# A change to a kernel

A Trainium2 kernel in Tile for eight cores. Each change is traced through the code before it is run; then its result is given, and at the end why.

## The inputs

From the reference program:

~~~python
D_MODEL = 1024
BATCH = 1
SEQ = 512
DEPTH = 2
N_MIXERS = 2
N_SSD = (DEPTH + 1) // 2
N_GMLP = DEPTH // 2
SSD_EXPAND = 2
SSD_INNER = SSD_EXPAND * D_MODEL
SSD_HEADDIM = 64
SSD_HEADS = SSD_INNER // SSD_HEADDIM
SSD_GROUPS = 8
SSD_STATE = 128
SSD_CONV_DIM = SSD_INNER + 2 * SSD_GROUPS * SSD_STATE
SSD_IN_DIM = 2 * SSD_INNER + 2 * SSD_GROUPS * SSD_STATE + SSD_HEADS
CONV_K = 4
CHUNK = 128
DT_MIN = 0.001
DT_MAX = 0.1
GMLP_INNER = 2 * D_MODEL
GMLP_GROUPS = 16
GMLP_GROUP_DIM = GMLP_INNER // GMLP_GROUPS
GMLP_CHUNK = 128
FFN_DIM = int(math.ceil((8 * D_MODEL / 3) / 256) * 256)
PLE_DIM = 256
RMS_EPS = 1e-6
LN_EPS = 1e-5
kernel_name = 'hybrid_ssd_gmlp_trunk'
_first_inputs = setup_float32
_narrow_inputs = setup_float32
~~~

The reference program's inputs, by name, type and shape, before any split over the cores:

~~~text
x: bfloat16 [1, 512, 1024]
p: bfloat16 [2, 1, 512, 256]
norm_mix: bfloat16 [2, 1024]
norm_ffn: bfloat16 [2, 1024]
ssd_w_in: bfloat16 [1, 1024, 6176]
ssd_conv_w: bfloat16 [1, 4, 4096]
ssd_conv_b: bfloat16 [1, 4096]
ssd_dt_bias: bfloat16 [1, 32]
ssd_a_log: bfloat16 [1, 32]
ssd_d: bfloat16 [1, 32]
ssd_norm_w: bfloat16 [1, 2048]
ssd_w_out: bfloat16 [1, 2048, 1024]
gmlp_w_in: bfloat16 [1, 1024, 4096]
gmlp_b_in: bfloat16 [1, 4096]
gmlp_ln_w: bfloat16 [1, 2048]
gmlp_ln_b: bfloat16 [1, 2048]
gmlp_w_s: bfloat16 [1, 16, 128, 128]
gmlp_b_s: bfloat16 [1, 16, 128]
gmlp_w_out: bfloat16 [1, 2048, 1024]
ffn_w_gate: bfloat16 [2, 1024, 2816]
ffn_w_up: bfloat16 [2, 1024, 2816]
ffn_w_down: bfloat16 [2, 2816, 1024]
ple_w_proj: bfloat16 [2, 256, 1024]
ple_norm: bfloat16 [2, 1024]
ple_gate_norm: bfloat16 [2, 1024]
ple_w_gate: bfloat16 [2, 1024, 1024]
final_norm: bfloat16 [1024]
~~~

## The kernel

This version passes the check below. Parts that the changes do not touch are left out, as marked.

~~~python
from concourse import mybir
import concourse.bass as bass
BF = mybir.dt.bfloat16
HF = mybir.dt.float16
F32 = mybir.dt.float32
ALU = mybir.AluOpType
ACT = mybir.ActivationFunctionType
# ... lines 8 to 14 stand in the diff
        "ssd_a_log": (None, W8),
        "ssd_d": (None, W8),
        "ssd_norm_w": (None, W8),
        "ssd_w_out": (None, W8, None),
        "gmlp_ln_w": (None, W8),
# ... lines 20 to 22 left out
        "gmlp_w_out": (None, W8, None),
        "ffn_w_gate": (None, None, W8),
        "ffn_w_up": (None, None, W8),
        "ffn_w_down": (None, W8, None),
    }
def kernel(tc, ins, outs):
# ... lines 29 to 35 stand in the diff
            earlier.ins.name,
            mybir.DependencyInfo(mybir.DependencyClass.Sync, mybir.DependencyReason.DATA),
            reason="issue order",
# ... lines 39 to 55 stand in the diff
            return pools[-1].tile(shape, dt, name=name)
        def et(shape, dt=BF, name=None):
            return ep.tile(shape, dt, name=name)
        def pt(shape, dt=F32, tag="a", name="pa"):
            return ps.tile(shape, dt, tag=tag, name=name, bufs={"a": 4, "t": 2, "s": 2}[tag])
        xr = et([128, 4, 1024], name="xr")
# ... lines 62 to 64 left out
        S.dma_start(out=vr0[:], in_=r2(ins["norm_mix"][0:1, :]))
        nc.sync.dma_start(out=xr[:, 0:2, :], in_=xin[:, 0:2, :])
        onesf = ct([128, 128], name="onesf")
# ... lines 68 to 70 left out
        ident = ct([128, 128], name="ident")
        P.affine_select(out=ident[:], in_=onesf[:], pattern=[[-1, 128]], compare_op=ALU.is_equal, fill=0.0, base=0, channel_multiplier=1)
        w_in = ins["ssd_w_in"][0]
        pid = nc.sync.partition_id()
# ... lines 75 to 87 left out
        P.dma_start(out=hv[:, 0, :], in_=ins["ssd_dt_bias"][0:1, :].to_broadcast((128, 4)))
        P.dma_start(out=hv[:, 1, :], in_=ins["ssd_a_log"][0:1, :].to_broadcast((128, 4)))
        vr1 = ct([22, 128], name="vr1")
# ... lines 91 to 93 left out
        P.dma_start(out=vr1[8:12, :], in_=cw[:, bass.ds(gpid * 128 + 2048, 128)])
        P.dma_start(out=vr1[12:16, :], in_=cw[:, bass.ds(gpid * 128 + 3072, 128)])
        P.dma_start(out=vr1[16:18, :], in_=r2(ins["ssd_conv_b"][:, bass.ds(gpid * 256, 256)]))
        P.dma_start(out=vr1[18:19, :], in_=ins["ssd_conv_b"][:, bass.ds(gpid * 128 + 2048, 128)])
        P.dma_start(out=vr1[19:20, :], in_=ins["ssd_conv_b"][:, bass.ds(gpid * 128 + 3072, 128)])
        P.dma_start(out=vr1[20:22, :], in_=r2(ins["ssd_norm_w"]))
        P.dma_start(out=hv[:, 2, :], in_=ins["ssd_d"][0:1, :].to_broadcast((128, 4)))
        tri = ct([128, 128], name="tri")
        P.affine_select(out=tri[:], in_=onesf[:], pattern=[[1, 128]], compare_op=ALU.is_ge, fill=0.0, base=0, channel_multiplier=-1)
        stri = ct([128, 128], name="stri")
        P.affine_select(out=stri[:], in_=onesf[:], pattern=[[-1, 128]], compare_op=ALU.is_gt, fill=0.0, base=0, channel_multiplier=1)
        mhalf = ct([128, 64], F32, name="mhalf")
        V.memset(mhalf[:], -0.5)
        def rsqrt(dst, src):
            p, n = src.shape
            P.tensor_tensor(dst, src, mhalf[0:p, 0:n], ALU.pow)
        xo = et([64, 1024], name="xo")
        po = et([64, 2, 256], name="po")
        vr2 = ct([68, 128], name="vr2")
        def late_rows():
            for j in range(4):
                P.dma_start(out=xo[16 * j : 16 * j + 16, :], in_=ins["x"][0][bass.ds(gpid * 16 + 128 * j, 16), :])
            P.dma_start(out=vr2[0:8, :], in_=r2(ins["norm_mix"][1:2, :]))
            P.dma_start(out=vr2[8:24, :], in_=r2(ins["norm_ffn"]))
            P.dma_start(out=vr2[24:40, :], in_=r2(ins["ple_norm"]))
            P.dma_start(out=vr2[40:56, :], in_=r2(ins["ple_gate_norm"]))
            P.dma_start(out=vr2[56:64, :], in_=ins["final_norm"][:].rearrange("(k c) -> k c", c=128))
            P.dma_start(out=vr2[64:66, :], in_=r2(ins["gmlp_b_in"][:, bass.ds(gpid * 256, 256)]))
            P.dma_start(out=vr2[66:68, :], in_=r2(ins["gmlp_ln_w"]))
            for j in range(4):
                P.dma_start(out=po[16 * j : 16 * j + 16, :, :], in_=ins["p"][:, 0, bass.ds(gpid * 16 + 128 * j, 16), :].rearrange("l t d -> t l d"))
        wo = et([128, 2, 1024], name="wo")
        nc.sync.dma_start(out=wo[:], in_=ins["ssd_w_out"][0].rearrange("(m p) c -> p m c", p=128))
        wg, wu, wd, wpg, wpp = [], [], [], [], []
        def load_ffn(l):
            g = ct([128, 8, 352], name=f"wg{l}")
            d1 = nc.sync.dma_start(out=g[:], in_=ins["ffn_w_gate"][l].rearrange("(k p) c -> p k c", p=128))
            u = ct([128, 8, 352], name=f"wu{l}")
            nc.sync.dma_start(out=u[:], in_=ins["ffn_w_up"][l].rearrange("(k p) c -> p k c", p=128))
            d = ct([128, 3, 1024], name=f"wd{l}")
            nc.sync.dma_start(out=d[:, 0:2, :], in_=ins["ffn_w_down"][l][0:256, :].rearrange("(k p) c -> p k c", p=128))
            nc.sync.dma_start(out=d[0:96, 2, :], in_=ins["ffn_w_down"][l][256:352, :])
            wg.append(g), wu.append(u), wd.append(d)
        def load_ple(l):
            pp = ct([128, 2, 1024], name=f"wpp{l}")
            nc.sync.dma_start(out=pp[:], in_=ins["ple_w_proj"][l].rearrange("(k p) c -> p k c", p=128))
            pg = ct([128, 8, 1024], name=f"wpg{l}")
            for q in range(2):
                nc.sync.dma_start(out=pg[:, 4 * q : 4 * q + 4, :], in_=ins["ple_w_gate"][l].rearrange("(k p) c -> p k c", p=128)[:, 4 * q : 4 * q + 4, :])
            wpp.append(pp), wpg.append(pg)
        load_ffn(0)
        load_ple(0)
        wgi = ct([128, 8, 512], name="wgi")
        gin = ins["gmlp_w_in"][0]
        nc.sync.dma_start(out=wgi[:, :, 256:512], in_=gin[:, bass.ds(pid * 256 + 2048, 256)].rearrange("(k p) c -> p k c", p=128))
        nc.sync.dma_start(out=wgi[:, :, 0:256], in_=gin[:, bass.ds(pid * 256, 256)].rearrange("(k p) c -> p k c", p=128))
        wsn = ct([128, 2, 128], name="wsn")
        nc.sync.dma_start(out=wsn[:], in_=ins["gmlp_w_s"][0].rearrange("g t s -> t g s"))
        bvv = ct([1, 256], name="bvv")
        nc.sync.dma_start(out=bvv[:], in_=ins["gmlp_b_in"][:, bass.ds(pid * 256 + 2048, 256)])
        bsr = ct([1, 2, 128], name="bsr")
        nc.sync.dma_start(out=bsr[:], in_=ins["gmlp_b_s"][:])
        lnbr = ct([1, 256], name="lnbr")
        nc.sync.dma_start(out=lnbr[:], in_=ins["gmlp_ln_b"][:])
        wgo = ct([128, 2, 1024], name="wgo")
        nc.sync.dma_start(out=wgo[:], in_=ins["gmlp_w_out"][0].rearrange("(m p) c -> p m c", p=128))
# ... lines 160 to 175 stand in the diff
            sems = list(cc.sems)
            def send(dst, src, **kw):
                sem = sems.pop(0)
                inc = cc.remote_dma_broadcast_einops(dst, src, remote_sem=sem, **kw)
                cc.wait_inc(sem, inc, acquire=[dst])
            pwm = pt([128, 256], F32, "s", "pss")
            for i in range(14):
# ... lines 183 to 187 left out
            vec1 = ct([128, 22], F32, name="vec1")
            vec = ct([128, 68], F32, name="vec")
            nmix = [nm0[:], vec[:, 0:8]]
            nffn = [vec[:, 8:16], vec[:, 16:24]]
            nple = [vec[:, 24:32], vec[:, 32:40]]
            nplg = [vec[:, 40:48], vec[:, 48:56]]
            nfin = vec[:, 56:64]
            def vecs(dst, src):
                n = dst.shape[1]
                pv = pt([128, n], BF, "t", "pt")
                T.transpose(pv[:], src[:], ident[0:n, 0:n])
                V.tensor_copy(dst[:], pv[:])
            identf = ct([128, 128], F32, name="identf")
# ... lines 201 to 203 left out
            hnT = et([128, 8, 512], HF, name="hnT")
            pre = et([128, 4, 515], HF, name="pre")
            V.memset(pre[:, :, 0:3], 0.0)
            rsb = et([128, 512], F32, name="rsb")
            ssx = ct([128, 4], F32, name="ssx")
            rsx = ct([128, 4], F32, name="rsx")
            def x_half(q):
                for j in (2 * q, 2 * q + 1):
                    sqx = wk.tile([128, 1024], BF, name="sqx")
                    if j % 2 == 0:
# ... lines 214 to 219 stand in the diff
                pb = pt([128, 256], F32, "s", "pss")
# ... lines 221 to 246 stand in the diff
                        ident[:].rearrange("p (h c) -> p h c", c=64),
                        hv[:, 2, 2 * m : 2 * m + 2].unsqueeze(2).to_broadcast((128, 2, 64)),
                        ALU.mult,
                    )
            dt = ct([128, 4, 4], F32, name="dt")
            dab = ct([128, 4, 4], name="dab")
            sm = ct([128, 4, 12], F32, name="sm")
            Lm = et([128, 4, 512], name="Lm")
            bc4 = lambda a: a.unsqueeze(1).to_broadcast((128, 2, 4))
            def decay(q):
                sl = slice(2 * q, 2 * q + 2)
                pd = pt([128, 2, 4], F32, "s", "pss")
                for jj in range(2):
# ... lines 260 to 265 stand in the diff
                V.tensor_tensor(v[:], v[:], bc4(hv[:, 0, :]), ALU.add)
                V.scalar_tensor_tensor(na[:], v[:], -1.0, v[:], ALU.mult, ALU.min)
                S.activation(na[:], na[:], ACT.Exp)
# ... lines 269 to 280 stand in the diff
                    V.tensor_tensor(
                        rh[:],
                        tri[:].unsqueeze(1).to_broadcast((128, 4, 128)),
# ... lines 284 to 292 stand in the diff
            h = ct([128, 8, 64], F32, name="h")
            pT = ct([128, 4, 64], name="pT")
            def own_rows():
                px = pt([128, 8, 64], BF, "t", "pt")
                for o in range(8):
                    T.transpose(px[:, o, :], xo[:, 128 * o : 128 * o + 128], ident[0:64, 0:64])
                V.tensor_copy(h[:], px[:])
                px = pt([128, 4, 64], BF, "t", "pt")
                for l in range(2):
                    for k in range(2):
                        T.transpose(px[:, 2 * l + k, :], po[:, l, 128 * k : 128 * k + 128], ident[0:64, 0:64])
                V.tensor_copy(pT[:], px[:])
            xbc = et([128, 4, 512], HF, name="xbc")
# ... lines 306 to 319 stand in the diff
                    pp = pt([128, N])
# ... lines 321 to 332 stand in the diff
                cs = slice(128 * j, 128 * j + 128)
                B, C = xbc[:, 2, cs], xbc[:, 3, cs]
                ptk = pt([128, 384], HF, "t", "pt")
                for c in range(3):
                    T.transpose(ptk[:, 128 * c : 128 * c + 128], xbc[:, c, cs], identh[:])
                pcb = pt([128, 128], F32, "s", "pss")
                T.matmul(pcb[:], B, C, start=True, stop=True)
                cbm = wk.tile([128, 128], BF, name="cbm")
                V.tensor_tensor(cbm[:], pcb[:], tri[:], ALU.mult)
                wm = wk.tile([128, 4, 128], BF, name="wm")
                V.tensor_tensor(wm[:], Lm[:, j, :].rearrange("p (h l) -> p h l", l=128), cbm[:].unsqueeze(1).to_broadcast((128, 4, 128)), ALU.mult)
                xd = wk.tile([128, 256], BF, name="xd")
                V.tensor_tensor(h4(xd[:]), h4(ptk[:, 0:256]), hb(dt[:, j, :]), ALU.mult)
                xe = wk.tile([128, 256], BF, name="xe")
# ... lines 347 to 352 stand in the diff
                    for hh in (2 * m, 2 * m + 1):
                        T.matmul(py[:, 64 * hh : 64 * hh + 64], wm[:, hh, :], xd[:, 64 * hh : 64 * hh + 64], start=False, stop=True, skip_group_check=True)
                if j > 0:
                    pyo = pt([128, 256])
                    T.matmul(pyo[:], C, st[:, j, :], start=True, stop=True)
                if j < 3:
                    pst = pt([128, 256])
                    T.matmul(pst[:], bt[:], xe[:], start=True, stop=True)
                    if j == 0:
                        V.tensor_copy(st[:, 1, :], pst[:])
                    else:
# ... lines 364 to 369 stand in the diff
                    V.tensor_tensor(h4(y1[:]), h4(pyo[:]), hb(sm[:, j, 0:4]), ALU.mult)
                    V.tensor_tensor(y1[:], y1[:], py[:], ALU.add)
                    V.tensor_tensor(g[:], y1[:], sz[:, j, :], ALU.mult)
                else:
                    V.tensor_tensor(g[:], py[:], sz[:, j, :], ALU.mult)
                gs = wk.tile([128, 256], BF, name="gs")
                ss = wk.tile([128, 1], F32, name="gss")
                S.activation(gs[:], g[:], ACT.Square, accum_out=ss[:])
                V.tensor_scalar(ss[:], ss[:], 1.0 / 256, 1e-5, ALU.mult, ALU.add)
# ... lines 379 to 417 stand in the diff
                    T.matmul(pn[:], sq[:, o, :], onesf[:, 0:1], start=o == 0, stop=o == 7)
                rs = wk.tile([nt, 1], F32, name="nrs")
# ... lines 420 to 461 stand in the diff
                for o in range(8):
                    for k in range(2):
# ... lines 464 to 504 stand in the diff
                rws = wk.tile([1, 2, 2, 128], BF, name="rws")
                rwf = wk.tile([1, 2, 128], F32, name="rwf")
# ... lines 507 to 512 stand in the diff
                    T.matmul(pc[:, g, :], lnbr[:, gs], rws[:, 0, g, :], start=True, stop=False)
# ... lines 514 to 586 stand in the diff
                    pf = pt([16, 512])
                    for o in range(4):
                        T.matmul(pf[:, 128 * o : 128 * o + 128], hw[:, 4 * i + o, :], identf[:], start=True, stop=True)
                    if i:
                        S.activation(ot[:, 512:1024], pf[:], ACT.Copy, scale=rs[:])
                    else:
# ... lines 593 to 653 stand in the diff
~~~

## The check

Each version is built for the chip and then run in the instruction-level simulator with its race detector on. The run must end, and the outputs must be finite and agree with the reference within bounds. A version can fail by a data race, a semaphore race, a deadlock, NaN or inf, wrong values, a read of memory that it has not written, or a refusal by the build. The simulator fills memory that was never written with NaN and refuses most reads of bytes that still belong to an earlier tile. Tile gives a tile its slot at its first write; tiles of one tag take their slots in the order in which the code first writes them, while other ready work may be reordered; a deadlock over slots is found when the kernel is built.

## Change 1, to the kernel above

~~~diff
--- before.py
+++ after.py
@@ -8,7 +8,35 @@
 AX = mybir.AxisListType
 G = [list(range(8))]
 W8 = ("core_a", "core_b", "hbm")
-PARTS = [(0, 1), (1, 1), (2, 1), (3, 1)]
+NP = 4
+SSD_TILES = ("sqx", "rh", "dtv", "dtn", "cbm", "wm", "xd", "xe", "bt", "sd", "g", "y1", "gs", "gss", "gn")
+class Steps:
+    def __init__(self):
+        self.now, self.live, self.done = 0.0, [], {}
+    def add(self, gen, prio):
+        self.live.append([gen, prio, self.now, None])
+    def fire(self, name, lat=0.0):
+        self.done[name] = self.now + lat
+    def run(self):
+        while self.live:
+            for th in self.live:
+                if th[3] is not None and th[3] in self.done:
+                    th[2], th[3] = max(th[2], self.done[th[3]]), None
+            free = [th for th in self.live if th[3] is None]
+            self.now = max(self.now, min(th[2] for th in free))
+            th = min((th for th in free if th[2] <= self.now), key=lambda th: (th[1], th[2]))
+            try:
+                r = next(th[0])
+            except StopIteration:
+                self.live.remove(th)
+                continue
+            if isinstance(r, str):
+                th[3] = r
+                continue
+            self.now += r[0]
+            th[2] = self.now + r[1]
+            if len(r) > 2:
+                th[1] = r[2]
 def input_shard_spec():
     return {
         "ssd_dt_bias": (None, W8),
@@ -29,7 +57,6 @@
     nc = tc.nc
     V, S, P, T = nc.vector, nc.scalar, nc.gpsimd, nc.tensor
     out = outs[0]
-    NP = len(PARTS)
     def dep(later, earlier):
         tc.add_manual_dep(
             later.ins,
@@ -39,17 +66,17 @@
         )
     with (
         tc.sbuf_pool(name="const", bufs=1) as cp,
-        tc.sbuf_pool(name="common", bufs=2) as common,
+        tc.sbuf_pool(name="common", bufs=3) as common,
         tc.psum_pool(name="ps", bufs=1) as ps,
     ):
         pools = [cp]
+        late_cm = []
         tmp_cm = tc.sbuf_pool(name="tmp0", bufs=2)
-        tmps = [tmp_cm.__enter__()]
+        tmp0 = tmp_cm.__enter__()
         class wk:
             @staticmethod
             def tile(shape, dt, name):
-                pool = common if name in ("a2s", "nsq", "nhw", "nrs", "hns") else tmps[-1]
-                return pool.tile(shape, dt, name=name)
+                return (tmp0 if name in SSD_TILES else common).tile(shape, dt, name=name)
         early_cm = tc.sbuf_pool(name="early", bufs=1)
         ep = early_cm.__enter__()
         def ct(shape, dt=BF, name=None):
@@ -160,16 +187,15 @@
         a2a_d, ag_d, st_d, fin_d = {}, {}, {}, {}
         shared = []
         fin = ct([64, 8, 1024], name="fin")
-        for q, (j0, nj) in enumerate(PARTS):
-            nt = 16 * nj
+        for q in range(NP):
             for s in range(4):
                 if s < 2:
-                    a2a_d[s, q] = ct([128, 8, 8 * nt], HF if s == 0 else BF, name=f"a2a{s}_{q}")
-                    ag_d[s, q] = ct([128, 8, 8, nt], HF, name=f"ag{s}_{q}")
+                    a2a_d[s, q] = ct([128, 8, 128], HF if s == 0 else BF, name=f"a2a{s}_{q}")
+                    ag_d[s, q] = ct([128, 8, 8, 16], HF, name=f"ag{s}_{q}")
                     shared += [a2a_d[s, q][:], ag_d[s, q][:]]
                 else:
                     a2a_d[s, q], ag_d[s, q] = a2a_d[1, q], ag_d[s - 2, q]
-            st_d[q] = ct([128, 8, nj, 6], F32, name=f"st{q}")
+            st_d[q] = ct([128, 8, 6], F32, name=f"st{q}")
             fin_d[q] = fin[16 * q : 16 * q + 16]
             shared += [st_d[q][:], fin_d[q]]
         with tc.collective(replica_groups=G, shared_outs=shared, sems=9 * NP) as cc:
@@ -214,6 +240,21 @@
                         S.activation(sqx[:], xr[:, j, :], ACT.Square, accum_out=ssx[:, j : j + 1])
                     else:
                         V.scalar_tensor_tensor(sqx[:], xr[:, j, :], 1.0, xr[:, j, :], ALU.mult, ALU.mult, accum_out=ssx[:, j : j + 1])
+                for k2 in range(4):
+                    px = pt([128, 2, 256], BF, "t", "pt")
+                    for kk in range(2):
+                        k = 2 * k2 + kk
+                        for jj in range(2):
+                            T.transpose(px[:, kk, 128 * jj : 128 * jj + 128], xr[:, 2 * q + jj, 128 * k : 128 * k + 128], ident[:])
+                    yield 0.26, 0
+                    for kk in range(2):
+                        k = 2 * k2 + kk
+                        dst = hnT[:, k, 256 * q : 256 * q + 256]
+                        if kk == 0:
+                            V.tensor_scalar(dst, px[:, kk, :], nmix[0][:, k : k + 1], None, ALU.mult)
+                        else:
+                            S.activation(dst, px[:, kk, :], ACT.Copy, scale=nmix[0][:, k : k + 1])
+            def x_rs(q):
                 sl = slice(2 * q, 2 * q + 2)
                 V.tensor_scalar(rsx[:, sl], ssx[:, sl], 1.0 / 1024, 1e-6, ALU.mult, ALU.add)
                 rsqrt(rsx[:, sl], rsx[:, sl])
@@ -221,26 +262,17 @@
                 for jj in range(2):
                     T.matmul(pb[:, 128 * jj : 128 * jj + 128], rsx[:, 2 * q + jj : 2 * q + jj + 1].to_broadcast((128, 128)), identf[:], start=True, stop=True)
                 S.copy(rsb[:, 256 * q : 256 * q + 256], pb[:])
-                for k2 in range(4):
-                    px = pt([128, 2, 256], BF, "t", "pt")
-                    for kk in range(2):
-                        k = 2 * k2 + kk
-                        for jj in range(2):
-                            T.transpose(px[:, kk, 128 * jj : 128 * jj + 128], xr[:, 2 * q + jj, 128 * k : 128 * k + 128], ident[:])
-                    for kk in range(2):
-                        k = 2 * k2 + kk
-                        dst = hnT[:, k, 256 * q : 256 * q + 256]
-                        if kk == 0:
-                            V.tensor_scalar(dst, px[:, kk, :], nmix[0][:, k : k + 1], None, ALU.mult)
-                        else:
-                            S.activation(dst, px[:, kk, :], ACT.Copy, scale=nmix[0][:, k : k + 1])
             dg = et([128, 4, 4, 128], HF, name="dg")
             dD = et([128, 2, 128], HF, name="dD")
             aneg = ct([128, 4], F32, name="aneg")
             def conv_setup():
                 for c in range(4):
-                    for t in range(4):
-                        P.tensor_scalar(dg[:, c, t, :], ident[:], vec1[:, 4 * c + t : 4 * c + t + 1], None, ALU.mult)
+                    (P if c % 2 else V).tensor_tensor(
+                        dg[:, c, :, :],
+                        ident[:].unsqueeze(1).to_broadcast((128, 4, 128)),
+                        vec1[:, 4 * c : 4 * c + 4].unsqueeze(2).to_broadcast((128, 4, 128)),
+                        ALU.mult,
+                    )
                 for m in range(2):
                     P.tensor_tensor(
                         dD[:, m, :].rearrange("p (h c) -> p h c", c=64),
@@ -260,6 +292,7 @@
                     j = 2 * q + jj
                     for k in range(8):
                         T.matmul(pd[:, jj, :], hnT[:, k, 128 * j : 128 * j + 128], wdt[:, k, :], start=k == 0, stop=k == 7)
+                x_rs(q)
                 v = wk.tile([128, 2, 4], F32, name="dtv")
                 na = wk.tile([128, 2, 4], F32, name="dtn")
                 V.tensor_tensor(v[:], pd[:], rsx[:, sl].unsqueeze(2).to_broadcast((128, 2, 4)), ALU.mult)
@@ -269,12 +302,14 @@
                 S.activation(na[:], na[:], ACT.Ln, bias=1.0)
                 V.scalar_tensor_tensor(dt[:, sl, :], v[:], 0.0, na[:], ALU.max, ALU.add)
                 V.tensor_tensor(dab[:, sl, :], dt[:, sl, :], bc4(aneg[:]), ALU.mult)
+                yield 0.6, 3.2
                 pm = pt([128, 2, 12], F32, "s", "pss")
                 for jj in range(2):
                     j = 2 * q + jj
                     for i, mt in enumerate((tri, stri, onesf)):
                         T.matmul(pm[:, jj, 4 * i : 4 * i + 4], mt[:], dab[:, j, :], start=True, stop=True)
                 S.activation(sm[:, sl, :], pm[:], ACT.Exp)
+                rhs = []
                 for jj in range(2):
                     j = 2 * q + jj
                     rh = wk.tile([128, 4, 128], BF, name="rh")
@@ -284,9 +319,14 @@
                         dab[:, j, :].unsqueeze(2).to_broadcast((128, 4, 128)),
                         ALU.mult,
                     )
+                    rhs.append(rh)
+                yield 0.15, 0.9
+                for jj in range(2):
                     pl = pt([128, 512])
-                    T.matmul(pl[:], stri[:], rh[:], start=True, stop=True)
-                    S.activation(Lm[:, j, :], pl[:], ACT.Exp)
+                    T.matmul(pl[:], stri[:], rhs[jj][:], start=True, stop=True)
+                    S.activation(Lm[:, 2 * q + jj, :], pl[:], ACT.Exp)
+                    yield 0.27, 0.3
+                E.fire(f"decay{q}", 0.6)
             def aneg_setup():
                 S.activation(aneg[:], hv[:, 1, :], ACT.Exp)
                 V.tensor_scalar(aneg[:], aneg[:], -1.0, None, ALU.mult)
@@ -306,14 +346,15 @@
             sz = et([128, 4, 256], F32, name="sz")
             yT = et([128, 2, 512], HF, name="yT")
             st = et([128, 5, 256], name="st")
-            def in_xbc(q):
+            def in_xbc(q, cs):
                 t0, N = 256 * q, 256
-                for c in range(4):
+                for c in cs:
                     w = (wx[:, :, 0:128], wx[:, :, 128:256], wb[:], wc[:])[c]
                     pp = pt([128, N])
                     for k in range(8):
                         T.matmul(pp[:], w[:, k, :], hnT[:, k, t0 : t0 + N], start=k == 0, stop=k == 7)
                     V.tensor_tensor(pre[:, c, 3 + t0 : 3 + t0 + N], pp[:], rsb[:, t0 : t0 + N], ALU.mult)
+                    yield 1.05, 0
             def conv(q):
                 t0, N = 256 * q, 256
                 for c in range(4):
@@ -321,12 +362,14 @@
                     for t in range(4):
                         T.matmul(pp[:], dg[:, c, t, :], pre[:, c, t0 + t : t0 + t + N], start=t == 0, stop=t == 3)
                     S.activation(xbc[:, c, t0 : t0 + N], pp[:], ACT.Silu, bias=vec1[:, 16 + c : 17 + c])
+                    yield 0.53, 0
             def in_z(q):
                 for j in (2 * q, 2 * q + 1):
                     pp = pt([128, 256])
                     for k in range(8):
                         T.matmul(pp[:], hnT[:, k, 128 * j : 128 * j + 128], wz[:, k, :], start=k == 0, stop=k == 7)
                     S.activation(sz[:, j, :], pp[:], ACT.Silu, scale=rsx[:, j : j + 1])
+                    yield 1.05, 0
             hb = lambda a: a.unsqueeze(2).to_broadcast((128, 4, 64))
             h4 = lambda a: a.rearrange("p (h c) -> p h c", c=64)
             def ssd_chunk(j):
@@ -347,6 +390,9 @@
                 P.tensor_tensor(h4(xe[:]), h4(xd[:]), hb(sm[:, j, 4:8]), ALU.mult)
                 bt = wk.tile([128, 128], BF, name="bt")
                 S.copy(bt[:], ptk[:, 256:384])
+                yield 0.35, 1.7
+                if j > 0:
+                    yield f"st{j}"
                 py = pt([128, 256])
                 for m in range(2):
                     T.matmul(py[:, 128 * m : 128 * m + 128], xbc[:, m, cs], dD[:, m, :], start=True, stop=False, skip_group_check=True)
@@ -364,6 +410,7 @@
                         sd = wk.tile([128, 256], F32, name="sd")
                         P.tensor_tensor(h4(sd[:]), h4(st[:, j, :]), hb(sm[:, j, 8:12]), ALU.mult)
                         V.tensor_tensor(st[:, j + 1, :], sd[:], pst[:], ALU.add)
+                    E.fire(f"st{j + 1}", 1.2)
                 g = wk.tile([128, 256], F32, name="g")
                 if j > 0:
                     y1 = wk.tile([128, 256], F32, name="y1")
@@ -379,39 +426,43 @@
                 rsqrt(ss[:], ss[:])
                 gn = wk.tile([128, 256], HF, name="gn")
                 V.tensor_scalar(gn[:], g[:], ss[:], None, ALU.mult)
+                yield 0.65, 3.4
                 pg = pt([128, 2, 128], HF, "t", "pt")
                 for m in range(2):
                     T.transpose(pg[:, m, :], gn[:, 128 * m : 128 * m + 128], identh[:])
                 for m in range(2):
                     V.tensor_scalar(yT[:, m, cs], pg[:, m, :], vec1[:, 20 + m : 21 + m], None, ALU.mult)
+                yield 0.13, 0.7
             def partial_send(s, q, rows, movs):
-                j0, nj = PARTS[q]
-                nt, N = 16 * nj, 128 * nj
-                src = wk.tile([128, 8, 8, nt], HF if s == 0 else BF, "a2s")
-                per = 512 // N
-                for o2 in range(8 // per):
-                    pp = pt([128, per, N])
-                    for oo in range(per):
-                        o = per * o2 + oo
+                src = wk.tile([128, 8, 8, 16], HF if s == 0 else BF, "a2s")
+                for o2 in range(2):
+                    pp = pt([128, 4, 128])
+                    for oo in range(4):
+                        o = 4 * o2 + oo
                         for i, (w, mv) in enumerate(zip(rows, movs)):
                             T.matmul(pp[:, oo, :], w[:, 128 * o : 128 * o + 128], mv, start=i == 0, stop=i == len(movs) - 1)
-                    dst = src[:, :, per * o2 : per * o2 + per, :].rearrange("p s o t -> p o s t")
-                    sv = pp[:].rearrange("p o (s t) -> p o s t", t=nt)
+                    dst = src[:, :, 4 * o2 : 4 * o2 + 4, :].rearrange("p s o t -> p o s t")
+                    sv = pp[:].rearrange("p o (s t) -> p o s t", t=16)
                     if o2 % 2:
                         S.copy(dst, sv)
                     else:
                         V.tensor_copy(dst, sv)
+                    if o2 == 0:
+                        yield 0.265 * len(movs), 0
                 send(a2a_d[s, q][:], src[:].rearrange("p s o t -> p s (o t)"), rearrange="R p S f -> S p R f")
+                yield 0.265 * len(movs), 3.6, q / 10
             def rows_of(q):
-                j0, nj = PARTS[q]
-                return h[:, :, 16 * j0 : 16 * (j0 + nj)]
+                return h[:, :, 16 * q : 16 * q + 16]
             def reduce_rows(s, q):
-                nt = 16 * PARTS[q][1]
-                pp = pt([128, 8, nt])
+                pp = pt([128, 8, 16])
                 for r in range(8):
                     T.matmul(pp[:].rearrange("p o t -> p (o t)"), ident[:], a2a_d[s, q][:, r, :], start=r == 0, stop=r == 7)
                 hr = rows_of(q)
                 V.tensor_tensor(hr, hr, pp[:], ALU.add)
+            def square_rows(q):
+                sq = wk.tile([128, 8, 16], BF, name="nsq")
+                S.activation(sq[:], rows_of(q), ACT.Square)
+                return sq
             def token_rs(sq, nt):
                 pn = pt([nt, 1], F32, "s", "pss")
                 for o in range(8):
@@ -420,42 +471,39 @@
                 V.tensor_scalar(rs[:], pn[:], 1.0 / 1024, 1e-6, ALU.mult, ALU.add)
                 rsqrt(rs[:], rs[:])
                 return rs
-            def token_rstd(sq, nt):
-                rs = token_rs(sq, nt)
+            def spread(rs, nt):
                 pb = pt([128, nt], F32, "s", "pss")
                 T.matmul(pb[:], rs[:].to_broadcast((nt, 128)), identf[0:nt, 0:nt], start=True, stop=True)
                 return pb
-            def norm_rows(q, w, name):
-                nt = 16 * PARTS[q][1]
+            def norm_send(s, q, w):
                 hr = rows_of(q)
-                sq = wk.tile([128, 8, nt], BF, name="nsq")
-                S.activation(sq[:], hr, ACT.Square)
-                hw = wk.tile([128, 8, nt], F32, name="nhw")
-                P.tensor_tensor(hw[:], hr, w.unsqueeze(2).to_broadcast((128, 8, nt)), ALU.mult)
-                rs = token_rstd(sq, nt)
-                hn = wk.tile([128, 8, nt], HF, name=name)
-                V.tensor_tensor(hn[:], hw[:], rs[:].unsqueeze(1).to_broadcast((128, 8, nt)), ALU.mult)
-                return hn
-            def norm_send(s, q, w):
-                hn = norm_rows(q, w, "hns")
-                d = ag_d[s, q]
-                send(d[:].rearrange("p r o t -> p r (o t)"), hn[:].rearrange("p o t -> p (o t)"), repeat="R p f -> S p R f")
+                sq = square_rows(q)
+                hw = wk.tile([128, 8, 16], F32, name="nhw")
+                P.tensor_tensor(hw[:], hr, w.unsqueeze(2).to_broadcast((128, 8, 16)), ALU.mult)
+                yield 0.1, 1.0
+                rs = token_rs(sq, 16)
+                yield 0.25, 1.2
+                pb = spread(rs, 16)
+                hn = wk.tile([128, 8, 16], HF, name="hns")
+                V.tensor_tensor(hn[:], hw[:], pb[:].unsqueeze(1).to_broadcast((128, 8, 16)), ALU.mult)
+                send(ag_d[s, q][:].rearrange("p r o t -> p r (o t)"), hn[:].rearrange("p o t -> p (o t)"), repeat="R p f -> S p R f")
+                yield 0.1, 2.6, 2 + s + q / 10
             def ffn(l, s_in, s_out, q):
-                nt, N = 16 * PARTS[q][1], 128 * PARTS[q][1]
                 d = ag_d[s_in, q]
-                mid = wk.tile([128, 3, N], BF, name="mid")
+                mid = wk.tile([128, 3, 128], BF, name="mid")
                 for t in range(3):
                     M = 128 if t < 2 else 96
-                    pgu = pt([128, 2, N])
+                    pgu = pt([128, 2, 128])
                     for i, w in enumerate((wg[l], wu[l])):
                         for k in range(8):
                             T.matmul(pgu[:M, i, :], w[:, k, 128 * t : 128 * t + M], d[:, :, k, :], start=k == 0, stop=k == 7)
-                    sg = wk.tile([128, N], F32, name="sg")
+                    sg = wk.tile([128, 128], F32, name="sg")
                     S.activation(sg[:M, :], pgu[:M, 0, :], ACT.Silu)
                     V.tensor_tensor(mid[:M, t, :], sg[:M, :], pgu[:M, 1, :], ALU.mult)
+                    yield 1.05, 0.9 if t == 2 else 0
                 rows = [wd[l][:, 0, :], wd[l][:, 1, :], wd[l][0:96, 2, :]]
                 movs = [mid[:, 0, :], mid[:, 1, :], mid[0:96, 2, :]]
-                partial_send(s_out, q, rows, movs)
+                yield from partial_send(s_out, q, rows, movs)
             eh = ct([128, 2, 8, 64], F32, name="eh")
             def ple_embed(l):
                 pe = pt([128, 8, 64])
@@ -464,41 +512,44 @@
                         T.matmul(pe[:, o, :], wpp[l][:, k, 128 * o : 128 * o + 128], pT[:, 2 * l + k, :], start=k == 0, stop=k == 1)
                 sq = wk.tile([128, 8, 64], BF, name="esq")
                 S.activation(sq[:], pe[:], ACT.Square)
-                rs = token_rstd(sq, 64)
                 ew = wk.tile([128, 8, 64], F32, name="ew")
                 V.scalar_tensor_tensor(ew[:], pe[:], 0.5, nple[l].unsqueeze(2).to_broadcast((128, 8, 64)), ALU.mult, ALU.mult)
-                V.tensor_tensor(eh[:, l, :, :], ew[:], rs[:].unsqueeze(1).to_broadcast((128, 8, 64)), ALU.mult)
+                yield 0.55, 1.0
+                rs = token_rs(sq, 64)
+                yield 0.25, 1.2
+                pb = spread(rs, 64)
+                V.tensor_tensor(eh[:, l, :, :], ew[:], pb[:].unsqueeze(1).to_broadcast((128, 8, 64)), ALU.mult)
+                yield 0.1, 0
             def ple(l, q):
-                j0, nj = PARTS[q]
-                nt = 16 * nj
                 hr = rows_of(q)
-                hg = wk.tile([128, 8, nt], HF, name="hg")
-                V.scalar_tensor_tensor(hg[:], hr, 1.0 / 16, nplg[l].unsqueeze(2).to_broadcast((128, 8, nt)), ALU.mult, ALU.mult)
-                sq = wk.tile([128, 8, nt], BF, name="nsq")
-                S.activation(sq[:], hr, ACT.Square)
-                e = eh[:, l, :, 16 * j0 : 16 * (j0 + nj)]
-                base = wk.tile([128, 8, nt], F32, name="pbase")
-                pp = pt([128, 8, nt])
+                hg = wk.tile([128, 8, 16], HF, name="hg")
+                V.scalar_tensor_tensor(hg[:], hr, 1.0 / 16, nplg[l].unsqueeze(2).to_broadcast((128, 8, 16)), ALU.mult, ALU.mult)
+                sq = square_rows(q)
+                e = eh[:, l, :, 16 * q : 16 * q + 16]
+                base = wk.tile([128, 8, 16], F32, name="pbase")
+                P.tensor_tensor(base[:], hr, e, ALU.add)
+                yield 0.53, 1.1
+                rs = token_rs(sq, 16)
+                pp = pt([128, 8, 16])
                 for o in range(8):
                     for k in range(8):
                         T.matmul(pp[:, o, :], wpg[l][:, k, 128 * o : 128 * o + 128], hg[:, k, :], start=k == 0, stop=k == 7)
-                rs = token_rstd(sq, nt)
-                rb = wk.tile([128, nt], F32, name="prb")
-                S.copy(rb[:], rs[:])
-                P.tensor_tensor(base[:], hr, e, ALU.add)
-                th = wk.tile([128, 8, nt], F32, name="pth")
-                V.tensor_tensor(th[:], pp[:], rb[:].unsqueeze(1).to_broadcast((128, 8, nt)), ALU.mult)
+                pb = spread(rs, 16)
+                rb = wk.tile([128, 16], F32, name="prb")
+                S.copy(rb[:], pb[:])
+                th = wk.tile([128, 8, 16], F32, name="pth")
+                V.tensor_tensor(th[:], pp[:], rb[:].unsqueeze(1).to_broadcast((128, 8, 16)), ALU.mult)
                 S.activation(th[:], th[:], ACT.Tanh, scale=8.0)
                 V.tensor_tensor(th[:], th[:], e, ALU.mult)
                 V.tensor_tensor(hr, base[:], th[:], ALU.add)
             wsT = ct([128, 2, 128], name="wsT")
             Cg = ct([128, 2, 128], F32, name="Cg")
-            epsc = ct([128, 1], F32, name="epsc")
             def gmlp_setup():
                 pw = pt([128, 2, 128], BF, "t", "pt")
                 for g in range(2):
                     T.transpose(pw[:, g, :], wsn[:, g, :], ident[:])
                 V.tensor_tensor(wsT[:], pw[:], tri[:].unsqueeze(1).to_broadcast((128, 2, 128)), ALU.mult)
+                yield 0.15, 0.8
                 prs = pt([128, 2, 128], F32, "s", "pss")
                 for g in range(2):
                     T.matmul(prs[0:1, g, :], onesf[:, 0:1], wsT[:, g, :], start=True, stop=True)
@@ -507,6 +558,7 @@
                 V.tensor_copy(rwf[:], prs[0:1, :, :])
                 V.tensor_copy(rws[:, 0, :, :], rwf[:])
                 V.tensor_tensor(rws[:, 1, :, :], rwf[:], rws[:, 0, :, :], ALU.subtract)
+                yield 0.15, 1.2
                 pc = pt([128, 2, 128], F32, "s", "pss")
                 for g in range(2):
                     gs = slice(128 * g, 128 * g + 128)
@@ -514,73 +566,55 @@
                     T.matmul(pc[:, g, :], lnbr[:, gs], rws[:, 1, g, :], start=False, stop=False)
                     T.matmul(pc[:, g, :], onesf[0:1, :], bsr[:, g, :], start=False, stop=True)
                 V.tensor_copy(Cg[:], pc[:])
-            vvs, uus = {}, {}
-            def gmlp_v(q):
-                j0, nj = PARTS[q]
+                yield 0.4, 0
+            def gmlp(q):
                 d = ag_d[1, q]
-                vv = wk.tile([128, nj, 256], F32, name="vv")
-                bst = wk.tile([128, nj, 6], F32, name="bst")
-                for jj in range(nj):
-                    dc = wk.tile([128, 8, 128], HF, name="dc")
-                    V.tensor_copy(
-                        dc[:].rearrange("p k (r i) -> p k r i", i=16),
-                        d[:, :, :, 16 * jj : 16 * jj + 16].rearrange("p r k i -> p k r i"),
-                    )
-                    pp = pt([128, 256])
+                dc = wk.tile([128, 8, 128], HF, name="dc")
+                V.tensor_copy(dc[:].rearrange("p k (r i) -> p k r i", i=16), d[:].rearrange("p r k i -> p k r i"))
+                uu = wk.tile([128, 2, 128], BF, name="uu")
+                def u_part(g):
+                    pu = pt([128, 128])
                     for k in range(8):
-                        T.matmul(pp[:], dc[:, k, :], wgi[:, k, 256:512], start=k == 0, stop=False)
-                    T.matmul(pp[:], onesf[0:1, :], bvv[:], start=False, stop=True)
-                    S.activation(vv[:, jj, :], pp[:], ACT.Gelu)
-                    V.bn_stats(bst[:, jj, :], vv[:, jj, :])
-                send(st_d[q][:].rearrange("p r j s -> p r (j s)"), bst[:].rearrange("p j s -> p (j s)"), repeat="R p f -> S p R f")
-                vvs[q] = vv
-            def gmlp_u(q):
-                j0, nj = PARTS[q]
-                N = 128 * nj
-                d = ag_d[1, q]
-                uu = wk.tile([128, 2, N], BF, name="uu")
-                pu = pt([128, 2, N])
+                        T.matmul(pu[:], wgi[:, k, 128 * g : 128 * g + 128], d[:, :, k, :], start=k == 0, stop=k == 7)
+                    S.activation(uu[:, g, :], pu[:], ACT.Gelu, bias=vec[:, 64 + g : 65 + g])
+                u_part(0)
+                yield 0.53, 0.3
+                vv = wk.tile([128, 256], F32, name="vv")
+                bst = wk.tile([128, 6], F32, name="bst")
+                pp = pt([128, 256])
+                for k in range(8):
+                    T.matmul(pp[:], dc[:, k, :], wgi[:, k, 256:512], start=k == 0, stop=False)
+                T.matmul(pp[:], onesf[0:1, :], bvv[:], start=False, stop=True)
+                S.activation(vv[:], pp[:], ACT.Gelu)
+                V.bn_stats(bst[:], vv[:])
+                send(st_d[q][:], bst[:], repeat="R p f -> S p R f")
+                yield 1.2, 0
+                u_part(1)
+                yield 0.53, 2.9, q / 10
+                mv = wk.tile([128, 2], F32, name="mv")
+                rs = wk.tile([128, 1], F32, name="lrs")
+                V.bn_aggr(mv[:], st_d[q][:].rearrange("p r s -> p (r s)"))
+                V.tensor_scalar(rs[:], mv[:, 1:2], 1e-5, None, ALU.add)
+                rsqrt(rs[:], rs[:])
+                vn = wk.tile([128, 256], BF, name="vn")
+                V.tensor_scalar(vn[:], vv[:], mv[:, 0:1], rs[:], ALU.subtract, ALU.mult)
+                yield 0, 1.9
+                pm = pt([128, 2, 128])
                 for g in range(2):
-                    for k in range(8):
-                        T.matmul(pu[:, g, :], wgi[:, k, 128 * g : 128 * g + 128], d[:, :, k, :], start=k == 0, stop=k == 7)
-                    S.activation(
-                        uu[:, g, :].rearrange("p (j r i) -> p r j i", j=nj, i=16),
-                        pu[:, g, :].rearrange("p (r j i) -> p r j i", j=nj, i=16),
-                        ACT.Gelu,
-                        bias=vec[:, 64 + g : 65 + g],
-                    )
-                uus[q] = uu
-            def gmlp_mix(q):
-                j0, nj = PARTS[q]
-                N = 128 * nj
-                vv, uu = vvs[q], uus[q]
-                mv = wk.tile([128, nj, 2], F32, name="mv")
-                rs = wk.tile([128, nj], F32, name="lrs")
-                vn = wk.tile([128, nj, 256], BF, name="vn")
-                agg = wk.tile([128, nj, 8, 6], F32, name="agg")
-                V.tensor_copy(agg[:], st_d[q][:].rearrange("p r j s -> p j r s"))
-                for jj in range(nj):
-                    V.bn_aggr(mv[:, jj, :], agg[:, jj, :, :].rearrange("p r s -> p (r s)"))
-                V.tensor_scalar(rs[:], mv[:, :, 1], 1e-5, None, ALU.add)
-                rsqrt(rs[:], rs[:])
-                for jj in range(nj):
-                    V.tensor_scalar(vn[:, jj, :], vv[:, jj, :], mv[:, jj, 0:1], rs[:, jj : jj + 1], ALU.subtract, ALU.mult)
-                gm = wk.tile([128, 2, N], BF, name="gm")
+                    T.matmul(pm[:, g, :], vn[:, 128 * g : 128 * g + 128], wsT[:, g, :], start=True, stop=True)
+                gm = wk.tile([128, 2, 128], BF, name="gm")
+                m1 = wk.tile([128, 2, 128], F32, name="m1")
                 for g in range(2):
-                    pm = pt([128, nj, 128])
-                    for jj in range(nj):
-                        T.matmul(pm[:, jj, :], vn[:, jj, 128 * g : 128 * g + 128], wsT[:, g, :], start=True, stop=True)
-                    m1 = wk.tile([128, nj, 128], F32, name="m1")
-                    V.scalar_tensor_tensor(m1[:], pm[:], vec[:, 66 + g : 67 + g], Cg[:, g, :].unsqueeze(1).to_broadcast((128, nj, 128)), ALU.mult, ALU.add)
-                    V.tensor_tensor(gm[:, g, :], m1[:].rearrange("p j t -> p (j t)"), uu[:, g, :], ALU.mult)
-                movs = [gm[:, g, :].rearrange("p (j r i) -> p r j i", j=nj, i=16) for g in range(2)]
-                partial_send(2, q, [wgo[:, g, :] for g in range(2)], movs)
+                    V.scalar_tensor_tensor(m1[:, g, :], pm[:, g, :], vec[:, 66 + g : 67 + g], Cg[:, g, :], ALU.mult, ALU.add)
+                V.tensor_tensor(gm[:], m1[:], uu[:], ALU.mult)
+                yield 0.14, 1.2
+                yield from partial_send(2, q, [wgo[:, g, :] for g in range(2)], [gm[:, g, :] for g in range(2)])
             def final_rows(q):
                 hr = rows_of(q)
                 hw = wk.tile([128, 8, 16], F32, name="nhw")
                 P.tensor_tensor(hw[:], hr, nfin.unsqueeze(2).to_broadcast((128, 8, 16)), ALU.mult)
-                sq = wk.tile([128, 8, 16], BF, name="nsq")
-                S.activation(sq[:], hr, ACT.Square)
+                sq = square_rows(q)
+                yield 0.1, 1.0
                 rs = token_rs(sq, 16)
                 ot = wk.tile([16, 1024], BF, name="ot")
                 for i in range(2):
@@ -593,61 +627,81 @@
                         V.tensor_scalar(ot[:, 0:512], pf[:], rs[:], None, ALU.mult)
                 send(fin_d[q], ot[:], repeat="R p f -> S p R f")
                 nc.sync.dma_start(out=out[0, 128 * q : 128 * q + 128, :].rearrange("(r i) d -> i r d", i=16), in_=fin_d[q])
-            def out_proj(q):
-                j0, nj = PARTS[q]
-                movs = [yT[:, m, 128 * j0 : 128 * (j0 + nj)].rearrange("p (j r i) -> p r j i", j=nj, i=16) for m in range(2)]
-                partial_send(0, q, [wo[:, m, :] for m in range(2)], movs)
-            x_half(0)
-            aneg_setup()
-            decay(0)
-            in_xbc(0)
-            x_half(1)
-            decay(1)
-            vecs(vec1, vr1)
-            conv_setup()
-            conv(0)
-            in_z(0)
-            in_xbc(1)
-            late_rows()
-            for j in range(2):
-                ssd_chunk(j)
-                out_proj(j)
-            conv(1)
-            in_z(1)
-            for j in range(2, 4):
-                ssd_chunk(j)
-                out_proj(j)
-            vecs(vec, vr2)
-            own_rows()
-            early_cm.__exit__(None, None, None)
-            tmp_cm.__exit__(None, None, None)
-            tmp_cm = tc.sbuf_pool(name="tmp1", bufs=2, reuse_waits="tile")
-            tmps.append(tmp_cm.__enter__())
-            late_cm = tc.sbuf_pool(name="late", bufs=1, reuse_waits="tile")
-            pools.append(late_cm.__enter__())
-            load_ffn(1)
-            load_ple(1)
+                yield 2.3, 0
+            E = Steps()
+            def front():
+                yield from x_half(0)
+                E.fire("x0", 0.4)
+                yield from in_xbc(0, (0, 1))
+                yield from x_half(1)
+                E.fire("x1", 0.4)
+                vecs(vec1, vr1)
+                conv_setup()
+                yield from in_xbc(0, (2, 3))
+                yield from conv(0)
+                E.fire("conv0", 0.4)
+                late_rows()
+                yield from in_z(0)
+                yield from in_xbc(1, (0, 1, 2, 3))
+                yield from conv(1)
+                E.fire("conv1", 0.4)
+                yield from in_z(1)
+                vecs(vec, vr2)
+                own_rows()
+                E.fire("own", 0.4)
+                yield 0.6, 0
+            def decay_thread(q):
+                yield f"x{q}"
+                if q == 0:
+                    aneg_setup()
+                yield from decay(q)
+            left = [0, 1, 2, 3]
+            def part(q):
+                yield f"conv{q // 2}"
+                yield f"decay{q // 2}"
+                yield from ssd_chunk(q)
+                yield from partial_send(0, q, [wo[:, m, :] for m in range(2)], [yT[:, m, 128 * q : 128 * q + 128] for m in range(2)])
+                left.remove(q)
+                if not left:
+                    switch()
+                yield "own"
+                reduce_rows(0, q)
+                yield from norm_send(0, q, nffn[0])
+                yield "late"
+                yield from ffn(0, 0, 1, q)
+                yield "embed0"
+                reduce_rows(1, q)
+                yield from ple(0, q)
+                yield 1.9, 3.0
+                yield from norm_send(1, q, nmix[1])
+                yield from gmlp(q)
+                reduce_rows(2, q)
+                yield from norm_send(2, q, nffn[1])
+                yield from ffn(1, 2, 3, q)
+                reduce_rows(3, q)
+                yield from ple(1, q)
+                yield 1.9, 3.0
+                yield from final_rows(q)
+            def switch():
+                early_cm.__exit__(None, None, None)
+                tmp_cm.__exit__(None, None, None)
+                late_cm.append(tc.sbuf_pool(name="late", bufs=1, reuse_waits="tile"))
+                pools.append(late_cm[0].__enter__())
+                load_ffn(1)
+                load_ple(1)
+                E.fire("late")
+            def embed_thread():
+                yield "late"
+                yield from ple_embed(0)
+                E.fire("embed0")
+                yield from gmlp_setup()
+                yield 0, 15
+                yield from ple_embed(1)
+            E.add(front(), 8)
+            for q in range(2):
+                E.add(decay_thread(q), -1)
             for q in range(NP):
-                reduce_rows(0, q)
-                norm_send(0, q, nffn[0])
-            ple_embed(0)
-            gmlp_setup()
-            for q in range(NP):
-                ffn(0, 0, 1, q)
-                reduce_rows(1, q)
-                ple(0, q)
-                norm_send(1, q, nmix[1])
-            ple_embed(1)
-            for q in range(NP):
-                gmlp_v(q)
-                gmlp_u(q)
-                gmlp_mix(q)
-                reduce_rows(2, q)
-                norm_send(2, q, nffn[1])
-            for q in range(NP):
-                ffn(1, 2, 3, q)
-                reduce_rows(3, q)
-                ple(1, q)
-                final_rows(q)
-            late_cm.__exit__(None, None, None)
-            tmp_cm.__exit__(None, None, None)
+                E.add(part(q), 1 + q / 10)
+            E.add(embed_thread(), 0.9)
+            E.run()
+            late_cm[0].__exit__(None, None, None)
~~~

### Trace

1. The diff, hunk by hunk.
 - `PARTS` is replaced by `NP = 4`, and a `Steps` class runs generators by simulated time and priority.
 - The pool `common` goes from 2 to 3 buffers. Names in `SSD_TILES` go to `tmp0`; every other temporary goes to `common`.
 - The shared tiles `a2a_d`, `ag_d`, `st_d` get fixed shapes.
 - `x_half` keeps the squares and transposes and gains yields. The `rsx`, `pb` and `rsb` lines move to a new `x_rs(q)`.
 - `conv_setup` builds `dg` with broadcast `tensor_tensor` on V and P.
 - `decay` calls `x_rs(q)`, collects two `rh` tiles, and fires `decay{q}`.
 - `in_xbc(q, cs)`, `conv`, `in_z`, `ssd_chunk`, `partial_send`, `norm_send`, `ffn`, `ple_embed`, `ple`, `gmlp` and `final_rows` become generators.
 - `gmlp` merges three functions.
 - The driver becomes threads: `front` (priority 8), two decay threads (-1), four parts (1 to 1.3), and an embed thread (0.9).

2. How `Steps.run` emits code. `r = next(th[0])` executes a generator up to its next `yield`, and nothing else is emitted meanwhile. A string yield parks the thread until that name is in `done`. `fire` only writes `self.done[name]`; it does not yield. So the order of emitted instructions follows exactly from the yields. Tile tracks dependencies in that order: a read emitted before a write of the same bytes cannot take its data from that write.

3. Collective semaphores. Does `sems=9 * NP` still suffice? Each part calls `partial_send` four times (s = 0, 1, 2, 3), `norm_send` three times, the `st_d` send once and the final send once: nine. Four parts make 36 pops from 36. The simulated clock uses only constants, so each core pops in the same order. The count closes.

4. Reuse of shared buffers. `a2a_d[2, q]` is `a2a_d[1, q]`. Could a peer overwrite s = 1 data still being read? A core sends s = 2 only after `gmlp(q)` consumed `ag_d[1, q]` from all peers, and each peer sent that after its `reduce_rows(1, q)`. The same chain through `ag_d[2, q]` covers s = 3. The second use of `ag_d[0, q]` follows receipt of s = 2 sends, which each peer issues after its `ffn(0, 0, 1, q)`. Data dependence orders these.

5. `conv_setup`. `dg[:, c, :, :]` is [128, 4, 128]; `ident` broadcasts over t and `vec1[:, 4 * c : 4 * c + 4]` over the last dim, so entry t holds diag of `vec1[:, 4c+t]`, as in the removed lines. All operands are SBUF starting at partition 0, legal on both V and P; the Trainium skill's page on the Vector engine asks that two SBUF inputs start in one quadrant, and they do. `vecs(vec1, vr1)` is emitted just before it.

6. `sz`. Does `ssd_chunk(j)` read `sz[:, j, :]` before `in_z` writes it? After `E.fire("conv0", 0.4)` at time F, the same step continues through `late_rows()` and emits `sz[:, 0, :]`, then the clock is F+1.05. Part 0 runs its first section and sleeps 1.7. Part 1 does the same, then needs `st1`. With two steps of `decay_thread(1)` in between, the front emits `sz[:, 1, :]` at about F+2.3, before part 0 wakes at about F+3.4. For chunks 2 and 3 the same pattern puts `sz[:, 3, :]` ahead of part 2's second section and hence of `st3`. No fault there.

7. The move of `x_rs`. The removed code in `x_half` wrote `rsb` before any `in_xbc`. Who writes `rsb` now, and when? The only printed write is
 `S.copy(rsb[:, 256 * q : 256 * q + 256], pb[:])`
 inside `x_rs`, and the only call is `x_rs(q)` inside `decay`. The decay thread starts with `yield f"x{q}"`. So `rsb[:, 0:256]` is written only after `x0` is in `done` and the scheduler returns to `decay_thread(0)`.

8. The readers of `rsb`. `in_xbc` contains
 `V.tensor_tensor(pre[:, c, 3 + t0 : 3 + t0 + N], pp[:], rsb[:, t0 : t0 + N], ALU.mult)`
 followed by `yield 1.05, 0`. The front says:
 `yield from x_half(0)`
 `E.fire("x0", 0.4)`
 `yield from in_xbc(0, (0, 1))`
 Run by hand: decay threads get their first `next` and park on `x0` and `x1`. The parts park on `conv0` and `conv1`, the embed thread on `late`. The front emits the squares and the k2 = 0 transposes and yields at 0.26; k2 = 1, 2, 3 yield at 0.52, 0.78, 1.04. The fifth `next` emits the k2 = 3 evacuations, `x_half` ends, and `fire` sets `done["x0"]` to 1.44. With no yield in between, `in_xbc` begins c = 0: eight matmuls into `pp`, then the V multiply with `rsb[:, 0:256]`. Only then comes the yield, and the clock is 2.09.

9. Can anything put `x_rs(0)` ahead of that multiply? The 0.4 latency and priority -1 matter only at the next pass of `run`, after the yield. At 2.09 `decay_thread(0)` is picked and emits `x_rs(0)`; c = 1 then sees a written `rsb`. For c = 0 the read precedes every write. `rsb = et([128, 512], F32, name="rsb")` comes with no memset, and the lines following it are printed up to `x_half`. Tile gives the slot at the first write, so `rsb` has not been filled at that read, and the later `S.copy` becomes a write after the read.

10. Other uses. `in_xbc(0, (2, 3))` and `in_xbc(1, ...)` run far later, past `x_rs(0)` and `x_rs(1)`. `rsx` is read by `in_z` after the decays and by `decay` after `x_rs`. `ssx` is written in the first step of `x_half`. Only c = 0 of the first half is affected.

11. `switch`. It runs when `left` empties after part 3's `partial_send(0, ...)`. The front has by then emitted `own_rows`, so no `early` or `tmp0` tile is named afterwards. Three `common` buffers under four parts could stall a fourth tile of a tag, but the parts run staggered by priority, and no cycle emerges from the printed lines.

12. Weighing. The early read of `rsb[:, 0:256]` by the first `in_xbc` multiply is fixed by the emission order on every schedule, and it lies near the start. The forecast is a read of memory not yet written, rejected at that access; a NaN in `pre` would only be its consequence.

Verdict before the run: it reads memory that it has not written, or goes out of bounds (chance of passing: 4 in 100).

### Result

The version was refused by the build.

~~~text
ValueError: Not enough space for pool "early" with 62.09375 kb per partition, max_allocated=0 in MemoryType.SB. There was 22.28125 kb per partition left
Pool allocated at kernel.py:97
~~~

## Trying a fix

The build refuses pool `early`: it needs 62.09375 kb, and 22.28125 kb is left. The change sends every name outside `SSD_TILES` to `common` at `bufs=3`. Those tiles total 18624 bytes, so `common` holds 54.5625 KiB while `early` is open. Even one buffer each frees only 36.375 KiB of the missing 39.8125. Only `a2s`, `nsq`, `nhw`, `nrs` and `hns` are written before "late". A repair must give the others space freed by `early` and `tmp0`; the pool `late`, already opened in `switch`, does so with three buffers per tag. Behind this lies the fault of steps 7 to 9: `in_xbc` reads `rsb` before `x_rs(0)` writes it. `in_xbc` must wait for a name fired after `x_rs(q)`, which also guards the second half.

~~~diff
--- before.py
+++ after.py
@@ -77,5 +77,9 @@
             @staticmethod
             def tile(shape, dt, name):
-                return (tmp0 if name in SSD_TILES else common).tile(shape, dt, name=name)
+                if name in SSD_TILES:
+                    return tmp0.tile(shape, dt, name=name)
+                if name in ("a2s", "nsq", "nhw", "nrs", "hns"):
+                    return common.tile(shape, dt, name=name)
+                return pools[-1].tile(shape, dt, tag=name, name=name, bufs=3)
         early_cm = tc.sbuf_pool(name="early", bufs=1)
         ep = early_cm.__enter__()
@@ -294,4 +298,5 @@
                         T.matmul(pd[:, jj, :], hnT[:, k, 128 * j : 128 * j + 128], wdt[:, k, :], start=k == 0, stop=k == 7)
                 x_rs(q)
+                E.fire(f"rs{q}")
                 v = wk.tile([128, 2, 4], F32, name="dtv")
                 na = wk.tile([128, 2, 4], F32, name="dtn")
@@ -348,4 +353,5 @@
             st = et([128, 5, 256], name="st")
             def in_xbc(q, cs):
+                yield f"rs{q}"
                 t0, N = 256 * q, 256
                 for c in cs:
~~~

`common` falls to 9.09375 KiB, so 67.75 KiB remains for `early`. After the switch 86.9375 KiB is free, against 82.46875 for `late` with its weights and three buffers of each late temporary. The front parks on "rs0" while `decay_thread(0)` is woken by "x0", so the wait cannot lock, and `rsb` is written before its first reader. The remaining risks are a cycle over slots among four interleaved parts and a fault hidden so far; both look less likely than a pass. Chance of passing: 75 in 100.

The patched version passed the check.

The pass confirms that the pools now fit, and no cycle over slots arose; the patched version was not run on a chip. The patch cures both faults, though no run tested the `rs{q}` wait alone. In the order of emission it holds the matmuls of c = 0 behind `x_rs(0)`; a wait just before the multiply would not. "A repair must give the others space" is false: one buffer each plus `wgi` and `wgo` (12,288 bytes) moved to `late` would also fit, though whether one buffer each avoids a cycle over slots was not tried. "`in_xbc` must wait" is too strong as well: calling `x_rs(q)` in `x_half(q)`, ahead of `in_xbc(q, ...)`, would also put the write first.

## Why change 1 failed

SBUF space per partition decides this: pools open together must fit together. Before the change, late temporaries went to `tmps[-1]`, by then "tmp1", opened only after `early_cm` and `tmp_cm` had been left, so they reused that space.

For `rsb` the rule is emission order: a read emitted before the write cannot take its data from it. `x_half(q)` used to emit the write of its half ahead of `in_xbc(q)`.

On a chip. The build refuses this version, so no program exists and nothing reaches a chip.

The trace in hindsight. The forecast was wrong. Step 1 noted that `common` goes "from 2 to 3 buffers" and "every other temporary goes to `common`", but no step added up bytes. Step 11 looked at those buffers only for stalls and assumed they fit.

The printed shapes would have shown the overflow. `common` holds about 54 KiB, two sets of `SSD_TILES` 19 KiB, the printed "early" tiles 50 KiB, and the printed const tiles over 105 KiB: `fin` 16, the `a2a` and `ag` tiles 32, the gMLP, FFN and PLE weights 49, the rest smaller. That passes the 224 KiB per partition that the Trainium skill's SBUF page gives, before any left-out line.

Steps 7 to 9 follow the printed order of the new code correctly. Step 7 is wrong about the old code in one point: it says that `rsb` was written "before any `in_xbc`", but `x_half(1)` came after `in_xbc(0)`; each half was written before its own `in_xbc`. The fault they found was never reached in a run: the build refused the failing version first, and the patched version already carries the wait that removes it. Step 12 ranked it first although space is refused at the build. Step 6 settled chunks 2 and 3 by "the same pattern" without running the clock.

To carry over. When a change moves temporaries from a pool that opened after others closed into one that lives beside them, or raises that pool's buffer count, add up shape times buffers for every pool alive at once.
